# A change to a kernel

A Trainium2 kernel in raw Bass. Each change is traced through the code before it is run; then its result is given, and at the end why.

## The inputs

From the reference program:

~~~python
D_MODEL = 1024
BATCH = 1
SEQ = 2048
DEPTH = 1
CHUNK = 64
ROPE_THETA = 10000.0
EPS = 1e-6
NEG_INF = -1e30
ATT_HEAD_DIM = 64
ATT_WIDTH = D_MODEL // 2
ATT_HEADS = ATT_WIDTH // ATT_HEAD_DIM
ATT_KV_HEADS = ATT_HEADS // 4
ATT_GROUP = ATT_HEADS // ATT_KV_HEADS
KV_WIDTH = ATT_KV_HEADS * ATT_HEAD_DIM
WINDOW = 128
WINDOW_CHUNKS = WINDOW // CHUNK
WIN_KEYS = WINDOW_CHUNKS * CHUNK
HGRN_WIDTH = D_MODEL - ATT_WIDTH
HGRN_EXPAND = 128
HGRN_HEADS = HGRN_WIDTH // HGRN_EXPAND
HGRN_HEAD_K = HGRN_EXPAND
HGRN_HEAD_V = HGRN_WIDTH // HGRN_HEADS
D_MIX = ATT_WIDTH + HGRN_WIDTH
_IN_SIZES = (ATT_WIDTH, KV_WIDTH, KV_WIDTH, ATT_WIDTH,
             HGRN_WIDTH, HGRN_WIDTH, HGRN_WIDTH, HGRN_WIDTH)
P_IN = int(sum(_IN_SIZES))
SPLIT_POINTS = tuple(int(v) for v in np.cumsum(_IN_SIZES)[:-1])
kernel_name = "hybrid_swa_sink_hgrn2_block"
_drawn_inputs = setup_inputs
def setup_inputs(seed: int = 0) -> dict:
    key = jax.random.key(seed)
    ks = jax.random.split(key, 8)
    x = jax.random.normal(ks[0], (BATCH, SEQ, D_MODEL), jnp.float32)
    w_norm_pre = 1.0 + 0.01 * jax.random.normal(ks[1], (DEPTH, D_MODEL), jnp.float32)
    w_in = jax.random.normal(ks[2], (DEPTH, D_MODEL, P_IN), jnp.float32) * D_MODEL ** -0.5
    attn_sinks = 0.5 * jax.random.normal(ks[3], (DEPTH, ATT_HEADS), jnp.float32)
    hgrn_lb = 0.1 * jax.random.normal(ks[4], (DEPTH + 1, HGRN_WIDTH), jnp.float32)
    hgrn_norm = 1.0 + 0.01 * jax.random.normal(ks[5], (DEPTH, HGRN_HEAD_V), jnp.float32)
    w_out = jax.random.normal(ks[6], (DEPTH, D_MIX, D_MODEL), jnp.float32) * D_MIX ** -0.5
    w_norm_post = 1.0 + 0.01 * jax.random.normal(ks[7], (DEPTH, D_MODEL), jnp.float32)
    return {"x": x, "w_norm_pre": w_norm_pre, "w_in": w_in, "attn_sinks": attn_sinks,
            "hgrn_lb": hgrn_lb, "hgrn_norm": hgrn_norm, "w_out": w_out,
            "w_norm_post": w_norm_post}
def setup_inputs(seed=0):
    import zlib
    import numpy as np
    out = dict(_drawn_inputs(seed))
    spreads = {}
    factors = {'w_norm_pre': 3.397, 'attn_sinks': 64.0, 'hgrn_norm': 37.797, 'w_norm_post': 46.243}
    for name, (base, spread) in spreads.items():
        noise = np.random.default_rng([zlib.crc32(name.encode()), seed]).standard_normal(out[name].shape)
        drawn = base * np.exp(spread * noise) if base else spread * noise
        out[name] = __import__('jax').numpy.asarray(drawn.astype(out[name].dtype))
    for name, factor in factors.items():
        out[name] = (out[name] * factor).astype(out[name].dtype)
    return out
~~~

## The kernel

This version passes the check below. Parts that the changes do not touch are left out, as marked.

~~~python
import math
from contextlib import ExitStack
import numpy as np
import concourse.bass as bass
from concourse import mybir
FP32 = mybir.dt.float32
FP32R = mybir.dt.float32r
INT32 = mybir.dt.int32
ALU = mybir.AluOpType
ACT = mybir.ActivationFunctionType
AX = mybir.AxisListType
P = 128
SEQ, D_MODEL = 2048, 1024
N = 512
TILES = SEQ // N
KT = D_MODEL // P
CHUNK = 64
CHUNKS = N // CHUNK
PAIRS = N // P
HEADS = 4
QT = 4
EPS = 1e-6
NEG_INF = -1e30
SCALE = 0.125
ROPE_THETA = 10000.0
K_TILE, V_TILE = 0, 1
Q0, Z0 = 2, 2 + QT
H0 = Z0 + QT
OUT0 = H0 + 4 * HEADS
WT = OUT0 + KT
ROPE_TILES = [K_TILE] + [Q0 + j for j in range(QT)]
RAW_SLOTS = 4
SPLIT_SLOT = [s for r in (4, 4, 4, 4, 4, 4, 4, 3, 3) for s in range(r)]
FAST = 2
T_TILES = 8
B11, B21, B12, B22 = OUT0, OUT0 + 2, OUT0 + 4, OUT0 + 6
T1, T3, T2, T4 = WT, WT + 2, WT + 4, WT + 6
P1A, P1B, P7A, P7B, P2A, P6A, P4A, P2B, P6B, P4B, P5A, P5B, P3A, P3B = range(OUT0, OUT0 + 14)
FAST_ROWS = [B11, B11 + 1, T3, T3 + 1, B21, T2, T4, B21 + 1, T2 + 1, T4 + 1, T1, T1 + 1, B22, B22 + 1]
FAST_WT = OUT0 + len(FAST_ROWS)
SPLIT_SLOT = SPLIT_SLOT * FAST + [w % 4 for w in range(FAST_WT)] * (TILES - FAST)
assert WT == 34 and OUT0 == 26 and FAST_WT % 4 == 0 and FAST == 2
UNITS = [(w, k, i) for w, ks in ((P1A, (0, 1)), (P1B, (2, 3)), (P7A, (0, 1)), (P7B, (2, 3)), (P2A, (0, 1)), (P6A, (0, 1)), (P4A, (0, 1)))
         for k in ks for i in range(2)]
UNITS += [(w, k, i) for w in (P2B, P6B, P4B) for k in (2, 3) for i in range(2)]
UNITS += [(P5A, k, i) for k in (0, 1) for i in range(2)] + [(P5B, k, i) for i in range(2) for k in (2, 3)]
UNITS += [(w, k, i) for i in range(2) for w, ks in ((P3A, (0, 1)), (P3B, (2, 3))) for k in ks]
S1, S2, S4 = range(3)
def index(t, w):
    return t * WT + w if t < FAST else FAST * WT + (t - FAST) * FAST_WT + w
def where(i):
    t, w = divmod(i, WT)
    return (t, w) if t < FAST else (FAST + (i - FAST * WT) // FAST_WT, (i - FAST * WT) % FAST_WT)
def tiles_of(t):
    return WT if t < FAST else FAST_WT
def rows_of(t, w):
    return FAST_ROWS[w - OUT0] if t >= FAST and w >= OUT0 else w
SCORES0 = Z0 + 2
PAIR0 = H0 + 3
XSQ = [s for s in range(PAIR0 + 3, OUT0) if (s - 1 - H0) % 4 != 0][:KT]
MIXA = {SCORES0 + CHUNKS + 4: (0, 1), SCORES0 + CHUNKS + 5: (2, 3)}
H_PARTS = {OUT0 + 1: (0, 1, 2), OUT0 + 2: (3, 4, 5), OUT0 + 3: (6, 7)}
XSUM = 2
V_TURN = SCORES0
V_PLACE = tuple(range(V_TILE + 1, V_TILE + 5))
STORES = ((2, (0, 1), 2), (3, (0,), 3), (3, (1,), 4), (0, (0, 1), 6), (1, (0, 1), 8))
LAST_STORES = STORES[:-1] + ((1, (0,), 7), (1, (1,), 8))
PLAIN_STORES = ((0, (0, 1), 1, 1), (1, (0, 1), 3, 0), (2, (0, 1), 4, 2), (3, (0,), 5, 0), (3, (1,), 6, 0))
SUMS_IN = (FAST - 1, H0 + 8), (FAST, 5)
SUMS_OUT = ((FAST - 1, WT - 2, 0), (FAST, 0, 2)), ((FAST, H0, 0), (FAST, H0 + 2, 2))
SUMS_AT = 5
RES_AT = ((WT - 3, WT - 1),) * FAST + ((None, None),) * (TILES - FAST - 1) + ((H0, H0 + 1),)
def forget(h):
    return H0 + 4 * h
def query(h):
    return H0 + 4 * h + 1
def value(h):
    return H0 + 4 * h + 2
def gate(h):
    return H0 + 4 * h + 3
def out_step(h):
    return gate(h) + (4 if h < HEADS - 1 else 2)
def before(i):
    return next((j for j in range(i - 1, -1, -1) if SPLIT_SLOT[j] == SPLIT_SLOT[i]), None)
def split_at(s):
    return [w for w in (s + 2, s + 3) if w - s == (2 if w % WT in (0, 1, 2, 31, 32, 33) else 3)]
def splits(t, s):
    return [t * WT + w for w in split_at(s) if 3 < t * WT + w < FRESH]
LATE = 6
FRESH = WT + LATE
DVE_LOW = range(4, FRESH)
FIRST_SPLIT = 2
ENTRY = [(w, k - lag, part) for first, last in ((0, 2), (2, 4), (4, 6), (6, 8)) for w in (K_TILE, V_TILE)
         for k in range(first, last + 1) for lag, part in ((0, 0), (1, 1), (1, 2)) if first <= k - lag < last]
Y_POOL = (0, 2)
P_STEP = SCORES0 + 2 * PAIRS - 1
DVE_TURN = 1
FILL = {1: 1, 2: 1}
class Count:
    def __init__(self, sem, per_tile, early=None):
        early = per_tile if early is None else early
        self.sem, self.sizes, self.per_tile = sem, [early] * FAST + [per_tile] * (TILES - FAST), max(early, per_tile)
    def start(self, engine):
        engine.sem_inc(self.sem, self.per_tile)
    def after(self, tile, i):
        assert -self.per_tile <= i < self.sizes[tile]
        return self.per_tile + (sum(self.sizes[:tile]) if tile >= 0 else tile * self.per_tile) + i + 1
def hybrid_block(nc, x, x_rows, weights, cos, sin, vectors, w_post, squares, out, kept):
    ctx = ExitStack()
    with ctx:
        def sb(name, shape, dt=FP32):
            return ctx.enter_context(nc.sbuf_tensor(name, [P] + shape, dt))
        def sem(name):
            return ctx.enter_context(nc.semaphore(name))
        raw_at = (nc.sbuf_base + 31) // 32 * 32
        sb("raw_area", [6, KT, P])
        w_raw = nc.alloc_sbuf_tensor_at("w_raw", [P, RAW_SLOTS, KT, P], FP32, offset=raw_at)
        s_hi, s_lo = (nc.alloc_sbuf_tensor_at(n, [P, 3, QT, 2 * P], FP32R, offset=raw_at + i * 12 * QT * 2 * P)
                      for i, n in enumerate(("s_hi", "s_lo")))
        x_in = sb("x_in", [KT, N])
        h_hi, h_lo = sb("h_hi", [KT, N], FP32R), sb("h_lo", [KT, N], FP32R)
        mix_hi, mix_lo = sb("mix_hi", [KT, N], FP32R), sb("mix_lo", [KT, N], FP32R)
        w_hi, w_lo = (sb(n, [max(SPLIT_SLOT) + 1, KT, P], FP32R) for n in ("w_hi", "w_lo"))
        q_gate = sb("q_gate", [2 * QT, N])
        queries = q_gate[:, 0:QT, :].rearrange("p q n -> p (q n)").rearrange(
            "p (h c j n) -> p h c j n", h=2, c=CHUNKS, j=2)
        p_flip = q_gate[:, 0:2, :].rearrange("p q (b n) -> p (q b) n", n=P)
        k_t = sb("k_t", [2, PAIRS + 1, CHUNK])
        k_slots = k_t[:, :, :, :].rearrange("p s i n -> p (s i) n")
        v_t = sb("v_t", [N])
        cos_t, sin_t = sb("cos_t", [N]), sb("sin_t", [N])
        f_a, f_b, f_c, f_d = (sb(f"f_{c}", [N]) for c in "abcd")
        g_a, g_b = sb("g_a", [N]), sb("g_b", [N])
        q_even, k_mid = sb("q_even", [N]), sb("k_mid", [N])
        q_mid = (q_even, v_t)
        v_r, z_r, h_mix = sb("v_r", [N]), sb("z_r", [N]), sb("h_mix", [N])
        probs_at = (nc.sbuf_base + 31) // 32 * 32
        probs = sb("probs", [8, P])
        probs_t = sb("probs_t", [8, P])
        t_probs = nc.alloc_sbuf_tensor_at("t_probs", [P, 2, 2, N], FP32R, offset=probs_at)
        t_more = nc.alloc_sbuf_tensor_at("t_more", [P, 2, 2, N], FP32R, offset=raw_at + 4 * RAW_SLOTS * KT * P)
        v_win = sb("v_win", [CHUNKS, P])
        kv_tok = sb("kv_tok", [2, N])
        v_spare = probs[:, PAIRS:, :].rearrange("p q n -> p (q n)")
        a_t = sb("a_t", [N])
        carry = sb("carry", [HEADS, P])
        read_state = sb("read_state", [PAIRS, P])
        x_sq, x_acc, x_scale = sb("x_sq", [N]), sb("x_acc", [N]), sb("x_scale", [N])
        reset = sb("reset", [N])
        ones_r = sb("ones_r", [P], FP32R)
        ones = ones_r[:, :].bitcast(FP32)
        sq_in = sb("sq_in", [2, P])
        ident = sq_in[:, 0, :]
        causal = sq_in[:, 1, :].bitcast(INT32)
        w_post_t = sb("w_post_t", [2, N])
        vec = sb("vec", [KT + 1 + 2 * HEADS + 8])
        w_pre, w_head = vec[:, 0:KT], vec[:, KT:KT + 1]
        lb_in, sink_in = vec[:, KT + 1:KT + 1 + 2 * HEADS], vec[:, KT + 1 + 2 * HEADS:]
        bounds = sb("bounds", [5 * HEADS])
        lb, lb_rest = bounds[:, 0:HEADS], bounds[:, HEADS:2 * HEADS]
        lb_e, lb_m = bounds[:, 2 * HEADS:4 * HEADS], bounds[:, 4 * HEADS:]
        sink8 = sb("sink8", [8])
        g_mid = sb("g_mid", [PAIRS])
        to_mid, to_end = sb("to_mid", [2, PAIRS]), sb("to_end", [2, PAIRS])
        to_next = sb("to_next", [PAIRS - 1])
        s_stats = sb("s_stats", [5, 8])
        top, s_max, s_sum, s_inv, sink_d = (s_stats[:, i, :] for i in range(5))
        o_sq, o_scale = v_r, v_r
        o_sq_hi, o_sq_lo = mix_hi[:, KT - 1, :], mix_lo[:, KT - 1, :]
        pair_state = probs[:, 0:PAIRS, :]
        a11, a21 = q_gate[:, QT:, 0:2 * P], q_gate[:, QT:, 2 * P:]
        s3 = q_gate[:, 0:2, :].rearrange("p q (k n) -> p (q k) n", k=2)
        s_tmp = q_gate[:, 2:4, :].rearrange("p q (k n) -> p (q k) n", k=2)[:, 0:3, :]
        p1 = [probs_t[:, 4 * i:4 * i + 4, :].rearrange("p b n -> p (b n)") for i in range(2)]
        u2 = [f_a[:, :], f_b[:, :]]
        u4 = [probs[:, 4 * i:4 * i + 4, :].rearrange("p b n -> p (b n)") for i in range(2)]
        t_hi = [t_more[:, 0, :, :], t_probs[:, 1, :, :], t_more[:, 1, :, :], t_probs[:, 0, :, :]], \
               [mix[:, 2 * i:2 * i + 2, :] for mix in (mix_hi, mix_lo) for i in range(2)]
        y_stats = sb("y_stats", [16])
        y_sq, y_bias, y_scale = y_stats[:, 0:8], y_stats[:, 8:12], y_stats[:, 12:16]
        eps = sb("eps", [1])
        bank = [ctx.enter_context(nc.psum_tensor(f"bank{i}", [P, N], FP32)) for i in range(4)]
        head_b = bank[3]
        score_b, turn_b = (ctx.enter_context(nc.psum_tensor(n, [P, 2, N], FP32)) for n in ("score_b", "turn_b"))
        sum_b, att_o, value_b, out_b = turn_b[:, 0, :], turn_b[:, 0, :], turn_b[:, 1, :], turn_b[:, 1, :]
        def acc(w):
            return bank[w % 4 if w <= query(0) else w % 3]
        y_bank = (score_b[:, 0, :], bank[2], bank[0], bank[1]), (turn_b[:, 0, :], score_b[:, 1, :], turn_b[:, 1, :], head_b)
        x_bank, w_bank = (score_b[:, 0, :], turn_b[:, 0, :]), (bank[2], bank[1])
        y_pair, v_bank = (bank[0], head_b), (turn_b[:, 1, :], score_b[:, 1, :])
        x_quarter = [sem(f"x_quarter{k}") for k in range(0, KT, 2)]
        tables_loaded, x_head = sem("tables_loaded"), sem("x_head")
        w_loaded = [sem(f"w_loaded{i}") for i in range(RAW_SLOTS)]
        w_half = [sem(f"w_half{i}") for i in range(2)]
        hi_half, lo_half = ([sem(f"{n}_half{i}") for i in range(2)] for n in ("hi", "lo"))
        w_saved = [sem(f"w_saved{i}") for i in range(max(SPLIT_SLOT) + 1)]
        w_ready = [sem(f"w_ready{i}") for i in range(max(SPLIT_SLOT) + 1)]
        res_loaded = sem("res_loaded")
        stored = [sem(f"stored{i}") for i in range(2)]
        def count(name, per_tile):
            return Count(sem(name), per_tile)
        tile_done = Count(sem("tile_done"), FAST_WT, WT - 2)
        half_done = Count(sem("half_done"), 3, 0)
        x_summed, y_done, values_turned = count("x_summed", 1), count("y_done", 8), count("values_turned", 1)
        scored, turned, weighed = (count(n, PAIRS) for n in ("scored", "turned", "weighed"))
        kv_turned, a_done, u_done = (count(n, HEADS) for n in ("kv_turned", "a_done", "u_done"))
        o_done, o_summed = count("o_done", HEADS), count("o_summed", HEADS)
        hi_split, swapped = count("hi_split", WT), count("swapped", len(ROPE_TILES))
        gate_ln, gate_sig = (count(n, QT + HEADS) for n in ("gate_ln", "gate_sig"))
        f_ln, f_sig, f_log, f_exp = (count(n, HEADS) for n in ("f_ln", "f_sig", "f_log", "f_exp"))
        p_exp, p_turned, v_win_ready = count("p_exp", PAIRS), count("p_turned", PAIRS), count("v_win_ready", 1)
        kv_ready, o_squared, o_rstd = (count(n, HEADS) for n in ("kv_ready", "o_squared", "o_rstd"))
        mixa_hi, mixh_hi = count("mixa_hi", QT), count("mixh_hi", HEADS)
        x_squared, h_hi_done = count("x_squared", KT), count("h_hi_done", KT)
        y_squared, x_rstd, y_rstd = count("y_squared", 8), count("x_rstd", 1), count("y_rstd", 4)
        act_step = count("act_step", 2 * (QT + HEADS) + 2 * HEADS + HEADS + 1 + 4)
        tile_read = count("tile_read", OUT0)
        roped = count("roped", len(ROPE_TILES))
        gate_arg = count("gate_arg", QT + HEADS)
        f_gate, f_scan = count("f_gate", HEADS), count("f_scan", HEADS)
        a_masked, state_done, carried, o_gated, head_mixed = (count(n, HEADS) for n in ("a_masked", "state_done", "carried", "o_gated", "head_mixed"))
        m_sub, gated = (count(n, PAIRS) for n in ("m_sub", "gated"))
        h_lo_done = count("h_lo_done", KT)
        gate_done = count("gate_done", QT + HEADS)
# ... lines 225 to 231 left out
        t_raw, t_sum, t_high, t_low, t_saved = (sem(n) for n in ("t_raw", "t_sum", "t_high", "t_low", "t_saved"))
        lo_split = count("lo_split", WT)
        k_mid_done, o_low = count("k_mid_done", HEADS), count("o_low", HEADS)
        p_normed = count("p_normed", PAIRS)
# ... lines 236 to 241 left out
        pool_setup = sem("pool_setup")
        def gate_log(t, i):
            return score_b[:, 0, :] if t >= FAST and i == QT + 2 else g_a[:, :]
        def forget_log(t, h):
            return turn_b[:, 0, :] if t >= FAST and h >= 2 else f_a[:, :]
        def forget_gate(t, h):
            return turn_b[:, 0, :] if t >= FAST and h >= 2 else f_b[:, :]
        def loaded(sems, uses, tile, i, n=1):
            return (sems, tile * (16 * n * uses) + 16 * n * (i + 1))
        def wait_raw(engine, i):
            engine.wait_ge(w_loaded[i % RAW_SLOTS], 16 * (i // RAW_SLOTS + 1))
        def uses(slot, start, end):
            return SPLIT_SLOT[start:end].count(slot)
        def wait_saved(engine, i):
            slot = SPLIT_SLOT[i]
            engine.wait_ge(w_saved[slot], 32 * uses(slot, LATE, min(i, FRESH)))
        def wait_slot(engine, i):
            if before(i) is None:
                return
            tile, v = where(before(i))
            if tile >= FAST:
                engine.wait_ge(tile_done.sem, tile_done.after(tile, v))
            elif v in (OUT0 + 3, WT - 1):
                engine.wait_ge(y_done.sem, y_done.after(tile, 3 if v == OUT0 + 3 else 7))
            else:
                engine.wait_ge(tile_done.sem, tile_done.after(tile, v - (v > OUT0 + 3)))
        def wait_split(engine, tile, w):
            slot, i = SPLIT_SLOT[index(tile, w)], index(tile, w)
            if i < FRESH:
                engine.wait_ge(lo_split.sem, lo_split.after(tile, w))
            else:
                engine.wait_ge(w_ready[slot], 32 * uses(slot, FRESH, i + 1))
        def v_tok(t, h):
            return v_spare if t >= DVE_TURN and h % 2 else kv_tok[:, 1, :]
        def blocks_done(t, h):
            return (t - DVE_TURN) * HEADS + h + 1
        def square(ap, i, j):
            return by_pair(ap)[32 * i:32 * i + 32, :, 32 * j:32 * j + 32]
        def state_pairs(t):
            return PAIRS if t + 1 < TILES else PAIRS - 1
        def chunk(c, n=1):
            return slice(c * CHUNK, (c + n) * CHUNK)
        def by_pair(ap):
            return ap.rearrange("p (q n) -> p q n", q=PAIRS)
        def pair(p):
            return slice(p * P, (p + 1) * P)
        block = ctx.enter_context(nc.Block())
        @block.sync
        def _(sp):
            def load_x(tile, k):
                if k == 0:
                    sp.wait_ge(h_lo_done.sem, h_lo_done.after(tile - 1, -1))
                    sp.wait_ge(x_squared.sem, x_squared.after(tile - 1, -1))
                    sp.wait_ge(finished.sem, finished.after(tile - 2, -1))
                    sp.wait_ge(finished_pool.sem, finished_pool.after(tile - 2, -1))
                sp.dma_start(x_in[:, k:k + 2, :],
                             x[bass.ts(tile, P), k * N:(k + 2) * N].rearrange("p (k n) -> p k n", n=N)).then_inc(x_quarter[k // 2], 16)
            def load_raw(i):
                if i >= RAW_SLOTS:
                    sp.wait_ge(lo_split.sem, lo_split.after(0, 0) + i - RAW_SLOTS)
                w, slot = i % WT, i % RAW_SLOTS
                sp.dma_start(w_raw[:, slot, :, :],
                             weights[w * P:(w + 1) * P, :].rearrange("p (k m) -> p k m", k=KT)).then_inc(w_loaded[slot], 16)
            def save_split(i):
                w, slot = i % WT, SPLIT_SLOT[i]
                sp.wait_ge(lo_split.sem, lo_split.after(0, 0) + i)
                for part, rows in ((w_hi, kept[0]), (w_lo, kept[1])):
                    sp.dma_start(rows[w * P:(w + 1) * P, :].rearrange("p (k m) -> p k m", k=KT),
                                 part[:, slot, :, :].bitcast(FP32)).then_inc(w_saved[slot], 16)
            def load_split(tile, w):
                slot, row = SPLIT_SLOT[index(tile, w)], rows_of(tile, w)
                wait_slot(sp, index(tile, w))
                wait_saved(sp, index(tile, w))
                if w == P7A and tile == FAST:
                    sp.wait_ge(t_saved, 16 * 2 * T_TILES)
                for part, rows in ((w_hi, kept[0]), (w_lo, kept[1])):
                    sp.dma_start(part[:, slot, :, :].bitcast(FP32),
                                 rows[row * P:(row + 1) * P, :].rearrange("p (k m) -> p k m", k=KT)).then_inc(w_ready[slot], 16)
            def load_sums(j):
                if j == 0:
                    sp.wait_ge(lo_split.sem, lo_split.after(0, 0) + FRESH - 1)
                else:
                    sp.wait_ge(t_saved, 16 * T_TILES)
                for r, w in enumerate((B11, B21, B12, B22)):
                    sp.dma_start(w_raw[:, r, :, :], weights[(w + j) * P:(w + j + 1) * P, :].rearrange("p (k m) -> p k m", k=KT)).then_inc(t_raw, 16)
            def save_sums(j, first):
                sp.wait_ge(t_high, 4 * j + first + 2)
                sp.wait_ge(t_low, 4 * j + first + 2)
                for r, w in ((0, T1), (2, T3)) if first == 0 else ((3, T2), (1, T4)):
                    rows = slice((w + j) * P, (w + j + 1) * P)
                    sp.dma_start(kept[0][rows, :].rearrange("p (k m) -> p k m", k=2), t_hi[j][r].bitcast(FP32)).then_inc(t_saved, 16)
                    sp.dma_start(kept[1][rows, :].rearrange("p (k m) -> p k m", k=KT), w_raw[:, r, :, :]).then_inc(t_saved, 16)
            def store_y(t, stores):
                for b, cols, pieces in stores:
                    sp.wait_ge(finished.sem, finished.after(t, pieces - 1))
                    sp.dma_start(out[bass.ds(t * N + b * P, P), cols[0] * N:(cols[-1] + 1) * N].rearrange("p (h n) -> p h n", n=N),
                                 q_gate[:, 2 * b + cols[0]:2 * b + cols[-1] + 1, :]).then_inc(stored[b // 2], 16)
            def load_tables(t):
                sp.wait_ge(roped.sem, roped.after(t - 1, -1))
                sp.dma_start(cos_t[:, :], cos[bass.ts(t, P), :]).then_inc(tables_loaded, 16)
                sp.dma_start(sin_t[:, :], sin[bass.ts(t, P), :]).then_inc(tables_loaded, 16)
            def load_residual(t, half):
                k = half * KT // 2
                if t + 1 < TILES:
                    sp.wait_ge(h_lo_done.sem, h_lo_done.after(t + 1, k + KT // 2 - 1))
                else:
                    sp.wait_ge(h_lo_done.sem, h_lo_done.after(t, -1))
                    sp.wait_ge(x_squared.sem, x_squared.after(t, -1))
                    sp.wait_ge(finished.sem, finished.after(t - 1, -1))
                    sp.wait_ge(finished_pool.sem, finished_pool.after(t - 1, -1))
                sp.dma_start(x_in[:, k:k + KT // 2, :].rearrange("p (b h) n -> p b (h n)", h=2),
                             x_rows[bass.ds(t * N + half * 2 * P, 2 * P), :].rearrange("(b p) f -> p b f", p=P)).then_inc(res_loaded, 16)
            def load_half(w, half):
                k = slice(half * KT // 2, (half + 1) * KT // 2)
                sp.dma_start(w_raw[:, w, k, :], weights[w * P:(w + 1) * P, half * KT // 2 * P:(half + 1) * KT // 2 * P].rearrange(
                    "p (k m) -> p k m", m=P)).then_inc(w_half[w] if half == 0 else w_loaded[w], 16)
            def load_first_x(k):
                sp.dma_start(x_in[:, k:k + 2, :], x[0:P, k * N:(k + 2) * N].rearrange("p (k n) -> p k n", n=N)).then_inc(x_quarter[k // 2], 16)
            sp.dma_start(x_in[:, 0, :], x[0:P, 0:N]).then_inc(x_head, 16)
            sp.dma_start(vec[:, :], vectors).then_inc(vec_loaded, 16)
            load_half(K_TILE, 0)
            sp.dma_start(x_in[:, 1, :], x[0:P, N:2 * N]).then_inc(x_quarter[0], 16)
            load_half(V_TILE, 0)
            load_first_x(2)
            load_half(K_TILE, 1)
            load_first_x(4)
            load_half(V_TILE, 1)
            load_first_x(6)
            for t in range(TILES):
                for w in range(tiles_of(t)):
                    i = index(t, w)
                    if FIRST_SPLIT <= i < FRESH:
                        load_raw(i)
                    if LATE + RAW_SLOTS <= i <= FRESH:
                        save_split(i - RAW_SLOTS)
                    if i == FRESH + 1:
                        for late in range(FRESH + 1 - RAW_SLOTS, FRESH):
                            save_split(late)
                    if i >= FRESH:
                        load_split(t, w)
                    if t == 0 and w == RAW_SLOTS:
                        load_tables(0)
                    if w - H0 in range(0, KT, 2) and t + 1 < TILES:
                        load_x(t + 1, w - H0)
                    if w == OUT0 and t + 1 < TILES:
                        load_tables(t + 1)
                    if (t, w) in SUMS_IN:
                        load_sums(SUMS_IN.index((t, w)))
                    for j in range(2):
                        for first in (0, 2):
                            if (t, w, first) in SUMS_OUT[j]:
                                save_sums(j, first)
                    if w == 1 and t > FAST:
                        load_residual(t - 1, 0)
                        load_residual(t - 1, 1)
                    if w == RAW_SLOTS - 1 and t > FAST:
                        store_y(t - 1, STORES)
                    if w == RES_AT[t][0]:
                        load_residual(t, 0)
                    if w == RES_AT[t][1]:
                        load_residual(t, 1)
            store_y(TILES - 1, LAST_STORES)
            sp.wait_ge(stored[0], 32 * TILES + 48)
            sp.wait_ge(stored[1], 48 * TILES + 32)
        @block.tensor
        def _(pe):
            for c in (tile_done, half_done, x_summed, y_done, values_turned, scored, turned, weighed, kv_turned, a_done, u_done, o_done, o_summed):
                c.start(pe)
            def sum_x(tile):
                if tile <= FAST:
                    pe.wait_ge(y_read.sem, y_read.after(tile, -4))
                else:
                    pe.wait_ge(y_posted.sem, y_posted.after(tile, -1))
                if tile:
                    pe.wait_ge(x_low, tile)
                    pe.matmul(sum_b, ones_r[:, :], mix_hi[:, 0, :], start=True, stop=False, skip_group_check=True)
                    pe.matmul(sum_b, ones_r[:, :], mix_lo[:, 0, :], start=False, stop=True,
                              skip_group_check=True).then_inc(x_summed.sem, 1)
                    return
                pe.wait_ge(x_added.sem, x_added.after(tile, KT - 2))
                pe.matmul(sum_b, ones, x_acc[:, :], start=True, stop=True).then_inc(x_summed.sem, 1)
            def products(t, w, m, last):
                k, part = m // 3, m % 3
                s = SPLIT_SLOT[index(t, w)]
                stationary, moving = ((w_hi, h_hi), (w_lo, h_hi), (w_hi, h_lo))[part]
                mm = pe.matmul(acc(w)[:, :], stationary[:, s, k, :], moving[:, k, :],
                               start=(m == 0), stop=(m == 3 * KT - 1), skip_group_check=True)
                if last:
                    mm.then_inc(tile_done.sem, 1)
            def out_product(t, half, k, b, part):
                w = OUT0 + 4 * half + k // 2
                mix, weight = ((mix_hi, w_hi), (mix_lo, w_hi), (mix_hi, w_lo))[part]
                mm = pe.matmul(y_bank[half][b][:, :], mix[:, k, b * P:(b + 1) * P],
                               weight[:, SPLIT_SLOT[index(t, w)], (k % 2) * 4:(k % 2) * 4 + 4, :].rearrange("p a m -> p (a m)"),
                               start=(k == 0 and part == 0), stop=(k == KT - 1 and part == 2), skip_group_check=True)
                if k == KT - 1 and part == 2:
                    mm.then_inc(y_done.sem, 1)
                return mm
            def scores(t, q):
                if q == 0:
                    pe.wait_ge(roped.sem, roped.after(t, QT))
                    if t <= FAST:
                        pe.wait_ge(y_read.sem, y_read.after(t, -1))
                    else:
                        pe.wait_ge(y_posted.sem, y_posted.after(t, -2))
                        pe.wait_ge(y_took.sem, y_took.after(t, -1))
                else:
                    pe.wait_ge(m_sub.sem, m_sub.after(t, q - 1))
                for h in range(HEADS):
                    if gate(h) + 1 == SCORES0 + 2 * q and t < DVE_TURN:
                        pe.wait_ge(kv_ready.sem, kv_ready.after(t, h))
                for odd in range(2):
                    for hp in range(2):
                        for g in range(2):
                            half = slice(64 * g, 64 * g + 64)
                            mm = pe.matmul(score_b[:, g, pair(2 * odd + hp)],
                                           queries[half, hp, 2 * q + odd, :, :].rearrange("p j n -> p (j n)"),
                                           k_slots[half, q:q + PAIRS + odd + 1:PAIRS + odd, :], start=True, stop=True)
                mm.then_inc(scored.sem, 1)
            def turn(t, q):
                pe.wait_ge(gated.sem, gated.after(t, q - 1))
                pe.wait_ge(p_normed.sem, p_normed.after(t, q))
                if q == 0:
                    pe.wait_ge(v_win_ready.sem, v_win_ready.after(t, 0))
                for b in range(8):
                    for j in range(2):
                        half = slice(64 * j, 64 * j + 64)
                        mm = pe.transpose(turn_b[:, j, chunk(b)], probs[half, b, :], ident[half, half])
                mm.then_inc(turned.sem, 1)
            def weigh(t, q):
                pe.wait_ge(p_turned.sem, p_turned.after(t, q))
                if q == PAIRS - 1 and t >= DVE_TURN:
                    pe.wait_ge(gated.sem, gated.after(t, q - 1))
                for odd in range(2):
                    for g in range(2):
                        i = 4 * g + 2 * odd
                        mm = pe.matmul(att_o[64 * g:64 * g + 64, 2 * P * odd:2 * P * (odd + 1)], v_win[:, 2 * q + odd, 64 * g:64 * g + 64],
                                       probs_t[:, i:i + 2, :].rearrange("p h n -> p (h n)"), start=True, stop=True)
                mm.then_inc(weighed.sem, 1)
            def turn_values(t):
                pe.wait_ge(tile_read.sem, tile_read.after(t, V_TILE))
                pe.wait_ge(y_read.sem, y_read.after(t, -2))
                for p in range(PAIRS):
                    mm = pe.transpose(value_b[:, pair(p)], v_t[:, pair(p)], ident)
                mm.then_inc(values_turned.sem, 1)
            def turn_head(t, h):
                pe.wait_ge(m_sub.sem, m_sub.after(t, PAIRS - 1 if gate(h) >= SCORES0 + CHUNKS else (gate(h) - SCORES0) // 2))
                pe.wait_ge(o_rstd.sem, o_rstd.after(t, h - 2))
                for a, src in enumerate((k_mid, v_r)):
                    for p in range(PAIRS):
                        for j in range(2):
                            half = slice(64 * j, 64 * j + 64)
                            mm = pe.transpose(score_b[:, j, chunk(PAIRS * a + p)], src[half, pair(p)], ident[half, half])
                mm.then_inc(kv_turned.sem, 1)
            def head_scores(t, h):
                pe.wait_ge(k_mid_done.sem, k_mid_done.after(t, h))
                pe.wait_ge(tile_read.sem, tile_read.after(t, value(h)))
                if t < DVE_TURN:
                    turn_head(t, h)
                if t + 1 < TILES or h == 0:
                    pe.wait_ge(carried.sem, carried.after(t, h - 1))
                else:
                    pe.wait_ge(state_done.sem, state_done.after(t, h - 1))
                for p in range(PAIRS):
                    mm = pe.matmul(head_b[:, pair(p)], k_mid[:, pair(p)], q_mid[h % 2][:, pair(p)], start=True, stop=True)
                mm.then_inc(a_done.sem, 1)
            def head_states(t, h):
                pe.wait_ge(kv_ready.sem, kv_ready.after(t, h))
                if t >= DVE_TURN:
                    pe.wait_ge(k_blocks, blocks_done(t, h))
                pe.wait_ge(a_masked.sem, a_masked.after(t, h))
                for p in range(state_pairs(t)):
                    mm = pe.matmul(head_b[:, pair(p)], kv_tok[:, 0, pair(p)], v_tok(t, h)[:, pair(p)], start=True, stop=True)
                mm.then_inc(u_done.sem, 1)
            def head_out(t, h):
                pe.wait_ge(state_done.sem, state_done.after(t, h))
# ... lines 518 to 526 left out
            def head_sum(t, h):
                pe.wait_ge(o_low.sem, o_low.after(t, h))
                if t >= DVE_TURN:
                    pe.wait_ge(m_sub.sem, m_sub.after(t, PAIRS - 1))
                    pe.wait_ge(o_rstd.sem, o_rstd.after(t, h - 1))
                pe.matmul(score_b[:, 1, :], ones_r[:, :], o_sq_hi, start=True, stop=False, skip_group_check=True)
                pe.matmul(score_b[:, 1, :], ones_r[:, :], o_sq_lo, start=False, stop=True,
                          skip_group_check=True).then_inc(o_summed.sem, 1)
            def scores_at(t, h):
                if h == 0:
                    return (gate(0), 14) if t < DVE_TURN else (gate(0) + 1, 4)
                return gate(h), (14, 20, 12, 16)[h] if t else (14, 16, 18, 18)[h]
# ... lines 539 to 595 left out
            def unit_waits(t, n, w, k, i):
# ... lines 597 to 607 left out
                if (w, k, i) == (P2A, 0, 1):
                    if t + 1 < TILES:
                        pe.wait_ge(carried.sem, carried.after(t, HEADS - 1))
                    else:
# ... lines 612 to 627 left out
            def unit(t, w, k, i):
# ... lines 629 to 638 left out
                into = w_bank if w in (P7A, P7B) else y_pair if w in (P2A, P2B) else v_bank if w in (P4A, P4B) else x_bank
                slot, half = SPLIT_SLOT[index(t, w)], slice(4 * (k % 2), 4 * (k % 2) + 4)
                for part in range(3):
                    mix, weight = ((hi, w_hi), (lo, w_hi), (hi, w_lo))[part]
# ... lines 643 to 657 left out
            for i in range(6):
                pe.matmul(head_b[:, 0:P], ones, ones, start=True, stop=True)
            for t in range(TILES):
                if t == 0:
                    for w, k, part in ENTRY:
# ... lines 663 to 697 left out
        def _(act):
# ... lines 699 to 703 left out
            def then(tile, instruction):
                instruction.then_inc(act_step.sem, 1)
                act.wait_ge(act_step.sem, act_step.after(tile, links[0]))
                links[0] += 1
            def split_hi(i):
                wait_slot(act, i)
                wait_saved(act, i)
                wait_raw(act, i)
                act.activation(w_hi[:, SPLIT_SLOT[i], :, :], w_raw[:, i % RAW_SLOTS, :, :], ACT.Copy).then_inc(hi_split.sem, 1)
            def log1p_exp(tile, src, dst):
                then(tile, act.activation(dst, src, ACT.Abs))
                then(tile, act.activation(dst, dst, ACT.Exp, scale=-1.0))
                return act.activation(dst, dst, ACT.Ln, bias=1.0)
            def gate_first(t, i):
                act.wait_ge(tile_read.sem, tile_read.after(t, Z0 + i if i < QT else gate(i - QT)))
                act.wait_ge(gate_done.sem, gate_done.after(t, i - 1))
                log1p_exp(t, g_b[:, :], gate_log(t, i)).then_inc(gate_ln.sem, 1)
            def gate_second(t, i):
                act.wait_ge(gate_arg.sem, gate_arg.after(t, i))
                act.activation(g_a[:, :], g_a[:, :], ACT.Exp).then_inc(gate_sig.sem, 1)
            def exp_scores(t, q):
                act.wait_ge(m_sub.sem, m_sub.after(t, q))
                act.activation(sink_d[:, :], sink_d[:, :], ACT.Exp, scale=SCALE)
                act.activation(probs[:, :, :], probs[:, :, :], ACT.Exp, scale=SCALE).then_inc(p_exp.sem, 1)
            def place_probs(t, first, last):
                act.wait_ge(turned.sem, turned.after(t, PAIRS - 1))
                act.wait_ge(weighed.sem, weighed.after(t, PAIRS - 2))
                for n in range(first, last):
                    i, j = slice(n // 4 * 32, n // 4 * 32 + 32), slice(n % 4 * 32, n % 4 * 32 + 32)
                    copy = act.activation(probs_t[j, :, i], p_flip[i, :, j], ACT.Copy)
                if last == 16:
                    copy.then_inc(p_turned.sem, 1)
            def place_values(t, h):
                act.wait_ge(v_blocks, blocks_done(t, h))
                act.wait_ge(o_done.sem, o_done.after(t, h - 2))
                for i in range(4):
                    for j in range(4):
                        copy = act.activation(square(v_tok(t, h), j, i), square(f_d[:, :], i, j), ACT.Copy)
                copy.then_inc(kv_ready.sem, 1)
            def rstd(tile, src, dst, width, bias=eps[:, :]):
                then(tile, act.activation(dst, src, ACT.Ln, scale=1.0 / width, bias=bias))
                return act.activation(dst, dst, ACT.Exp, scale=-0.5)
            def square_x(tile, k):
                act.wait_ge(x_quarter[k // 2], 16 * (tile + 1))
                if k:
                    act.wait_ge(x_added.sem, x_added.after(tile, k - 2))
                dst = x_acc if k == 0 else x_sq
                act.activation(dst[:, :], x_in[:, k, :], ACT.Square).then_inc(x_squared.sem, 1)
            def round_h(tile, k):
                act.activation(h_hi[:, k, :], x_in[:, k, :], ACT.Copy, scale=w_pre[:, k:k + 1]).then_inc(h_hi_done.sem, 1)
            def square_y(t, half, b):
                i = 4 * half + b
                act.wait_ge(y_done.sem, y_done.after(t, i))
                act.wait_ge(y_squared.sem, y_squared.after(t, i - 1))
                act.activation(f_c[:, :], y_bank[half][b][:, :], ACT.Square, accum_out=y_sq[:, i:i + 1]).then_inc(y_squared.sem, 1)
            def keep(t, i, src, dst):
                act.activation(dst, src, ACT.Copy).then_inc(y_kept.sem, 1)
            def square_fast(t, i, src, column):
                act.wait_ge(y_squared.sem, y_squared.after(t, i - 1))
                act.activation(f_c[:, :], src, ACT.Square, accum_out=y_sq[:, column:column + 1]).then_inc(y_squared.sem, 1)
            def scale_of(t, i, b):
                if i == 0:
                    act.wait_ge(y_biased.sem, y_biased.after(t, 0))
                act.wait_ge(y_squared.sem, y_squared.after(t, 4 + i))
                rstd(t, y_sq[:, 4 + b:5 + b], y_scale[:, b:b + 1], D_MODEL, y_bias[:, b:b + 1]).then_inc(y_rstd.sem, 1)
            def sums_high(k):
                act.wait_ge(t_sum, k + 1)
                if k == 4:
                    act.wait_ge(t_saved, 16 * T_TILES)
                r = (0, 2, 3, 1)[k % 4]
                act.activation(t_hi[k // 4][r], w_raw[:, r, :, :].rearrange("p k m -> p (k m)").rearrange("p (k n) -> p k n", k=2), ACT.Copy).then_inc(t_high, 1)
            act.wait_ge(vec_loaded, 16)
            act.wait_ge(x_head, 16)
            def first_hi(w, half):
                k = slice(half * KT // 2, (half + 1) * KT // 2)
                act.wait_ge(w_half[w] if half == 0 else w_loaded[w], 16)
                act.activation(w_hi[:, w, k, :], w_raw[:, w, k, :], ACT.Copy).then_inc(hi_half[w] if half == 0 else hi_split.sem, 1)
# ... lines 781 to 800 left out
            act.activation(lb_e[:, :], lb_e[:, :], ACT.Exp).then_inc(act_setup, 1)
            for t in range(TILES):
                links[0] = 0
                for s in range(WT):
                    q, odd = divmod(s - SCORES0, 2)
                    h, kind = divmod(s - 1 - H0, 4) if H0 < s <= OUT0 else (0, None)
                    z = s - 1 - Z0 if 0 <= s - 1 - Z0 < QT else None
                    if s == XSUM:
                        act.wait_ge(x_summed.sem, x_summed.after(t, 0))
                        rstd(t, sum_b, x_scale[:, :], D_MODEL).then_inc(x_rstd.sem, 1)
                    for k in H_PARTS.get(s, ()) if t + 1 < TILES else ():
                        round_h(t + 1, k)
                    if s == K_TILE + 1:
# ... lines 814 to 923 left out
                    for j in MIXA.get(s, ()) if t < FAST else ():
                        act.wait_ge(gated.sem, gated.after(t, PAIRS - 1))
                        act.activation(mix_hi[:, j, :], q_gate[:, QT + j, :], ACT.Copy).then_inc(mixa_hi.sem, 1)
                    if s in XSQ and t + 1 < TILES:
                        square_x(t + 1, XSQ.index(s))
                    if s == OUT0 + 4 and t < FAST:
# ... lines 930 to 940 left out
                else:
# ... lines 942 to 964 left out
                    scale_of(t, 3, 1)
                if t + 1 < TILES:
                    act.wait_ge(x_added.sem, x_added.after(t + 1, KT - 2))
                    act.activation(mix_hi[:, 0, :], x_acc[:, :], ACT.Copy).then_inc(x_high, 1)
# ... lines 969 to 978 left out
        def _(dve):
# ... lines 980 to 984 left out
            def then(tile, instruction):
                instruction.then_inc(dve_step.sem, 1)
                dve.wait_ge(dve_step.sem, dve_step.after(tile, links[0]))
                links[0] += 1
            def low_h(tile, k):
                dve.wait_ge(h_hi_done.sem, h_hi_done.after(tile, k))
                dve.scalar_tensor_tensor(h_lo[:, k, :], x_in[:, k, :], w_pre[:, k:k + 1], h_hi[:, k, :],
                                         ALU.mult, ALU.subtract).then_inc(h_lo_done.sem, 1)
            def split_lo(i):
                dve.wait_ge(hi_split.sem, hi_split.after(0, 0) + i)
                if i in (DVE_LOW.start, DVE_LOW.stop):
                    dve.wait_ge(lo_split.sem, lo_split.after(0, 0) + i - 1)
                s = SPLIT_SLOT[i]
                dve.tensor_tensor(w_lo[:, s, :, :], w_raw[:, i % RAW_SLOTS, :, :], w_hi[:, s, :, :], ALU.subtract).then_inc(lo_split.sem, 1)
            dve.memset(ones, 1.0).then_inc(dve_setup, 1)
            dve.memset(by_pair(reset[:, :])[:, :, 1:P], 1.0)
# ... lines 1001 to 1003 left out
            def first_lo(w, half):
                k = slice(half * KT // 2, (half + 1) * KT // 2)
                dve.wait_ge(*((hi_half[w], 1) if half == 0 else (hi_split.sem, hi_split.after(0, w))))
                dve.tensor_tensor(w_lo[:, w, k, :], w_raw[:, w, k, :], w_hi[:, w, k, :],
                                  ALU.subtract).then_inc(lo_half[w] if half == 0 else lo_split.sem, 1)
# ... lines 1009 to 1042 left out
            def per_chunk(ap):
                return ap.rearrange("p (c n) -> p c n", n=CHUNK)
# ... lines 1045 to 1063 left out
            def gate_scale(t, w, i):
                dve.wait_ge(tile_done.sem, tile_done.after(t, w))
                dve.wait_ge(gate_done.sem, gate_done.after(t, i - 1))
                dve.tensor_tensor(g_b[:, :], acc(w)[:, :], x_scale[:, :], ALU.mult).then_inc(tile_read.sem, 1)
            def gate_first(t, i):
                dve.wait_ge(gate_ln.sem, gate_ln.after(t, i))
                dve.scalar_tensor_tensor(g_a[:, :], g_b[:, :], 0.0, gate_log(t, i), ALU.min, ALU.subtract).then_inc(gate_arg.sem, 1)
            def gate_second(t, i, dst):
                dve.wait_ge(gate_sig.sem, gate_sig.after(t, i))
                if i < QT:
                    dve.tensor_tensor(dst, g_b[:, :], g_a[:, :], ALU.mult).then_inc(gate_done.sem, 1)
                else:
                    dve.scalar_tensor_tensor(dst, g_b[:, :], w_head, g_a[:, :], ALU.mult, ALU.mult).then_inc(gate_done.sem, 1)
            def mask_head(t, h):
                dve.wait_ge(a_done.sem, a_done.after(t, h))
                if t:
                    dve.tensor_scalar(read_state[:, 0, :], carry[:, h, :], to_mid[:, h % 2, 0:1], None, ALU.mult)
                dve.copy_predicated(by_pair(a_t[:, :]), causal.unsqueeze(1).broadcast_to([P, PAIRS, P]),
                                    by_pair(head_b[:, :])).then_inc(a_masked.sem, 1)
            def carry_head(t, h):
# ... lines 1084 to 1087 left out
                for p in range(1, PAIRS):
# ... lines 1089 to 1095 left out
                    if p < state_pairs(t):
                        then(t, follows)
                if t + 1 < TILES:
                    dve.tensor_scalar(carry[:, h, :], pair_state[:, PAIRS - 1, :], to_end[:, h % 2, PAIRS - 1:], None, ALU.mult).then_inc(carried.sem, 1)
            def turn_keys(t, h):
                dve.wait_ge(k_mid_done.sem, k_mid_done.after(t, h))
                dve.wait_ge(u_done.sem, u_done.after(t, h - 1))
                for i in range(4):
                    for j in range(4):
                        last = dve.transpose(square(kv_tok[:, 0, :], j, i), square(k_mid[:, :], i, j))
                last.then_inc(k_blocks, 1)
            def gate_head(t, h):
                dve.wait_ge(gate_done.sem, gate_done.after(t, QT + h))
                dve.wait_ge(o_squared.sem, o_squared.after(t, h))
                dve.wait_ge(mixh_lo.sem, mixh_lo.after(t, h - 1))
                if t >= FAST:
                    dve.wait_ge(s_made.sem, s_made.after(t, h - 1))
                dve.tensor_tensor(h_mix[:, :], out_b, z_r[:, :], ALU.mult).then_inc(o_gated.sem, 1)
            def mix_head(t, h):
                dve.wait_ge(o_rstd.sem, o_rstd.after(t, h))
                dve.wait_ge(o_gated.sem, o_gated.after(t, h))
                dve.tensor_tensor(h_mix[:, :], h_mix[:, :], o_scale[:, :], ALU.mult).then_inc(head_mixed.sem, 1)
# ... lines 1118 to 1149 left out
            def copy_y(t, half, b):
                dve.wait_ge(y_squared.sem, y_squared.after(t, 4 * half + b))
                dve.tensor_tensor(q_gate[:, 2 * b + half, :], y_bank[half][b][:, :], w_post_t[:, half, :], ALU.mult).then_inc(y_read.sem, 1)
            def sum_head(t, h):
                dve.wait_ge(head_mixed.sem, head_mixed.after(t, h))
                dve.wait_ge(s_low.sem, s_low.after(t, h - 1))
                dve.tensor_tensor(s_tmp[:, S2, :], h_mix[:, 2 * P:], s3[:, h, :], ALU.subtract).then_inc(s_step, 1)
                dve.tensor_tensor(s_tmp[:, S1, :], h_mix[:, 2 * P:], a21[:, h, :], ALU.add)
                dve.wait_ge(s_step, (t - FAST) * HEADS + h + 1)
                dve.tensor_tensor(s_tmp[:, S4, :], h_mix[:, 0:2 * P], s_tmp[:, S2, :], ALU.subtract).then_inc(s_made.sem, 1)
# ... lines 1160 to 1172 left out
            def took(t, i, dst, a, b):
                dve.tensor_tensor(dst, a, b, ALU.add).then_inc(y_took.sem, 1)
            def post(t, i, src, b, half):
                dve.tensor_tensor(q_gate[:, 2 * b + half, :], src, w_post_t[:, half, :], ALU.mult).then_inc(y_posted.sem, 1)
            def finish_y(t, b, half):
                y = q_gate[:, 2 * b + half, :]
                dve.scalar_tensor_tensor(y, y, y_scale[:, b:b + 1], x_in[:, 2 * b + half, :], ALU.mult, ALU.add).then_inc(finished.sem, 1)
            def post_last(t, i):
                dve.wait_ge(y_squared.sem, y_squared.after(t, 6 + i))
                post(t, 6 + i, x_bank[i], i, 1)
            def out_fast(t):
# ... lines 1184 to 1207 left out
                for i in range(2):
                    dve.wait_ge(y_took.sem, y_took.after(t, 6 + i))
                    post(t, 4 + i, u4[i], 2 + i, 1)
                if t + 1 < TILES:
                    for i in range(2):
                        post_last(t, i)
# ... lines 1214 to 1216 left out
                for i, b in enumerate((2, 3, 0, 1)):
                    if t + 1 == TILES and b < 2:
                        post_last(t, b)
                    dve.wait_ge(y_rstd.sem, y_rstd.after(t, i))
                    finish_y(t, b, 0)
                    dve.wait_ge(y_posted.sem, y_posted.after(t, (6, 7, 4, 5)[b]))
                    finish_y(t, b, 1)
            for t in range(TILES):
                links[0] = 0
                for s in range(WT):
                    q, odd = divmod(s - SCORES0, 2)
                    h_of, kind = divmod(s - 1 - H0, 4) if H0 < s <= OUT0 else (0, None)
                    if kind == 3:
                        mask_head(t, h_of)
# ... lines 1231 to 1261 left out
                    if kind == 2:
# ... lines 1263 to 1275 left out
                        for i in splits(t, s - 1) if t == 0 else ():
                            split_lo(i)
                    for k in H_PARTS.get(s, ()) if t + 1 < TILES else ():
                        low_h(t + 1, k)
                    if not odd and 0 <= q < PAIRS:
# ... lines 1281 to 1355 left out
                for b in range(4):
                    if b == 3 and t + 1 < TILES:
                        dve.wait_ge(x_high, t + 1)
                        dve.tensor_tensor(mix_lo[:, 0, :], x_acc[:, :], mix_hi[:, 0, :], ALU.subtract).then_inc(x_low, 1)
# ... lines 1360 to 1368 left out
        def _(pool):
# ... lines 1370 to 1372 left out
            def split_lo(i):
                pool.wait_ge(hi_split.sem, hi_split.after(0, 0) + i)
                if i in (DVE_LOW.start, DVE_LOW.stop):
                    pool.wait_ge(lo_split.sem, lo_split.after(0, 0) + i - 1)
                s = SPLIT_SLOT[i]
                pool.tensor_tensor(w_lo[:, s, :, :], w_raw[:, i % RAW_SLOTS, :, :], w_hi[:, s, :, :], ALU.subtract).then_inc(lo_split.sem, 1)
            def add_x(tile, k):
                pool.wait_ge(x_squared.sem, x_squared.after(tile, k))
                pool.wait_ge(x_added.sem, x_added.after(tile, k - 2))
                pool.tensor_tensor(x_acc[:, :], x_acc[:, :], x_sq[:, :], ALU.add).then_inc(x_added.sem, 1)
# ... lines 1383 to 1387 left out
            pool.wait_ge(lo_split.sem, lo_split.after(0, 3))
            for t in range(TILES):
                for s in range(WT):
                    q, odd = divmod(s - SCORES0, 2)
                    h_of, kind = divmod(s - 1 - H0, 4) if H0 < s <= OUT0 else (0, None)
                    for h in range(HEADS):
                        if s == out_step(h) + 1:
                            pool.wait_ge(o_squared.sem, o_squared.after(t, h))
                            pool.tensor_tensor(o_sq_lo, o_sq[:, :], o_sq_hi, ALU.subtract).then_inc(o_low.sem, 1)
                    if s - 1 in XSQ[1:] and t + 1 < TILES:
                        add_x(t + 1, XSQ.index(s - 1))
                    if t >= FAST and s - 1 in MIXA:
# ... lines 1400 to 1440 left out
def rope_tables():
    half = 32
    inv = np.float32(ROPE_THETA) ** (-np.arange(half, dtype=np.float32) / np.float32(half))
    angle = inv[:, None] * np.arange(SEQ, dtype=np.float32)[None, :]
    cos, sin = np.cos(angle), np.sin(angle)
    cos, sin = np.concatenate([cos] * 4, axis=0), np.concatenate([-sin, sin, -sin, sin], axis=0)
    tiled = lambda a: np.ascontiguousarray(a.reshape(P, TILES, N).transpose(1, 0, 2).reshape(TILES * P, N), dtype=np.float32)
    return tiled(cos), tiled(sin)
def kernel(x, w_norm_pre, w_in, attn_sinks, hgrn_lb, hgrn_norm, w_out, w_norm_post):
    import concourse.bacc as bacc
    from concourse.bass_utils import run_bass_kernel_spmd
    x = np.asarray(x)
    by_tile = x[0].reshape(TILES, N, KT, P).transpose(0, 3, 2, 1).reshape(TILES * P, KT * N)
    cos, sin = rope_tables()
    by_partition = lambda v: np.asarray(v).reshape(-1, P).T
# ... lines 1456 to 1468 left out
    aps = [nc.dram_tensor(name, a.shape, FP32, kind="ExternalInput").ap() for name, a in arrays.items()]
    out = nc.dram_tensor("out", (SEQ, D_MODEL), FP32, kind="ExternalOutput").ap()
    kept = [nc.dram_tensor(f"kept_{part}", ((WT + T_TILES) * P, KT * P), FP32, kind="Internal").ap() for part in ("hi", "lo")]
# ... lines 1472 to 1475 left out
~~~

## The check

Each version is built for the chip and then run in the instruction-level simulator with its race detector on. The run must end, and the outputs must be finite and agree with the reference within bounds. A version can fail by a data race, a semaphore race, a deadlock, NaN or inf, wrong values, a read of memory that it has not written, or a refusal by the build. The simulator fills memory that was never written with NaN and refuses most reads of bytes that still belong to an earlier tile.

## Change 1, to the kernel above

~~~diff
--- before.py
+++ after.py
@@ -38,7 +38,7 @@
 P1A, P1B, P7A, P7B, P2A, P6A, P4A, P2B, P6B, P4B, P5A, P5B, P3A, P3B = range(OUT0, OUT0 + 14)
 FAST_ROWS = [B11, B11 + 1, T3, T3 + 1, B21, T2, T4, B21 + 1, T2 + 1, T4 + 1, T1, T1 + 1, B22, B22 + 1]
 FAST_WT = OUT0 + len(FAST_ROWS)
-SPLIT_SLOT = SPLIT_SLOT * FAST + [w % 4 for w in range(FAST_WT)] * (TILES - FAST)
+SPLIT_SLOT += [w % 4 for w in range(WT)] + [(WT + w) % 4 for w in range(FAST_WT)] * (TILES - FAST)
 assert WT == 34 and OUT0 == 26 and FAST_WT % 4 == 0 and FAST == 2
 UNITS = [(w, k, i) for w, ks in ((P1A, (0, 1)), (P1B, (2, 3)), (P7A, (0, 1)), (P7B, (2, 3)), (P2A, (0, 1)), (P6A, (0, 1)), (P4A, (0, 1)))
          for k in ks for i in range(2)]
@@ -67,7 +67,7 @@
 LAST_STORES = STORES[:-1] + ((1, (0,), 7), (1, (1,), 8))
 PLAIN_STORES = ((0, (0, 1), 1, 1), (1, (0, 1), 3, 0), (2, (0, 1), 4, 2), (3, (0,), 5, 0), (3, (1,), 6, 0))
 SUMS_IN = (FAST - 1, H0 + 8), (FAST, 5)
-SUMS_OUT = ((FAST - 1, WT - 2, 0), (FAST, 0, 2)), ((FAST, H0, 0), (FAST, H0 + 2, 2))
+SUMS_OUT = ((FAST, 0, 0), (FAST, 1, 2)), ((FAST, H0, 0), (FAST, H0 + 2, 2))
 SUMS_AT = 5
 RES_AT = ((WT - 3, WT - 1),) * FAST + ((None, None),) * (TILES - FAST - 1) + ((H0, H0 + 1),)
 def forget(h):
@@ -86,7 +86,7 @@
     return [w for w in (s + 2, s + 3) if w - s == (2 if w % WT in (0, 1, 2, 31, 32, 33) else 3)]
 def splits(t, s):
     return [t * WT + w for w in split_at(s) if 3 < t * WT + w < FRESH]
-LATE = 6
+LATE = 2
 FRESH = WT + LATE
 DVE_LOW = range(4, FRESH)
 FIRST_SPLIT = 2
~~~

### Trace

1. Hunks in order.
   - Hunk 1 rebuilds `SPLIT_SLOT`. Tile 0 keeps its 34 entries, tile 1 becomes `w % 4`, and tiles 2 and 3 become `(34 + w) % 4`. It touches the slots of `w_hi`, `w_lo`, `w_saved` and `w_ready`.
   - Hunk 2 moves the first pair of `SUMS_OUT` to (2, 0, 0) and (2, 1, 2). It touches `save_sums`, `t_high`, `t_low` and `t_saved`.
   - Hunk 3 sets `LATE` to 2, so `FRESH` is 36 instead of 40. It touches `load_raw`, `save_split`, `load_split`, `wait_saved`, `wait_split` and `DVE_LOW`.

2. Slots. The list built from (4 seven times, 3, 3) gives w 0..27 as w % 4, then 28→0, 29→1, 30→2, 31→0, 32→1, 33→2. The new tile 1 gives 0→0, 1→1, 2→2, 3→3, ..., 31→3, 32→0, 33→1. Tile 2 starts at slot 2. Length is 34 + 34 + 80 = 148, as before, and the largest slot is still 3, so no buffer or semaphore list changes size.

3. Is every kept row still written? `save_split` is called with i - 4 for 6 <= i <= 36, which saves splits 2..32. At i = 37 the loop `range(FRESH + 1 - RAW_SLOTS, FRESH)` saves 33, 34, 35. Rows are `i % WT`, so 2..33 come from tile 0 and 0, 1 from splits 34 and 35. All 34 rows are covered.

4. Row against slot: `load_split` waits on the slot it overwrites, not the slot its row was saved from. Tile 1 row 31 now loads into slot 3 but was saved from slot 0. Is that row's DRAM write ordered? The load at i = 38 (w = 4, slot 0) makes the same SP stream wait for `32 * uses(0, 2, 36)`, which includes split 31's save. SP would issue the later load of row 31 only after that, so this question closes, provided SP gets there.

5. Boundary before the first reload. For split 34 (slot 0), Activation calls `wait_saved`, whose count is `uses(0, 2, 34)`, ending with split 31. Save 31 is issued at i = 35, before any reload. For split 35 (slot 1) the last counted use is split 32, whose save is issued at i = 36 ahead of `load_split`. Both saves wait only for lower splits in `lo_split`, so neither forms a cycle by itself.

6. The first reload is i = 36, that is t = 1, w = 2, slot 2. SP order in that trip: `if LATE + RAW_SLOTS <= i <= FRESH: save_split(i - RAW_SLOTS)` issues save 32; `if i == FRESH + 1` is false; `if i >= FRESH: load_split(t, w)` runs. Inside it, `wait_slot` has `before(36)` = 33, which asks for `y_done.after(0, 7)`, tile 0's last output product. Then `wait_saved(sp, 36)` runs.

7. What value does that wait need? `engine.wait_ge(w_saved[slot], 32 * uses(slot, LATE, min(i, FRESH)))` is `uses(2, 2, 36)`. Slot 2 is held by splits 2, 6, 10, 14, 18, 22, 26, 30 and 33: nine, so the wait is for 288. Saves issued by then reach split 32; those of slot 2 are 2, 6, ..., 30: eight, each `.then_inc(w_saved[slot], 16)` twice, 256 in all. Split 33's save is issued only at i = 37, on the same SP stream, behind this wait. 256 never becomes 288.

8. Does the old code meet the same shape? There `FRESH` is 40 and the first reload is i = 40, slot 2. `uses(2, 6, 40)` ends with split 36, whose save is issued in that same trip before the load. Splits 37, 38, 39, saved one trip later, hold slots 3, 0, 1. The wait is met. With the new cut the three delayed saves are 33, 34, 35 with slots 2, 0, 1, and the tile 0 tail of three-slot rounds puts slot 2 among them. The count is therefore a real mismatch, not a convention of the passing code.

9. Could another increment of `w_saved[2]` help? In the printed lines only `save_split` increments it, and each call is on SP. The left-out `weight_tiles` cannot advance SP's own stream. PE needs `w_ready[2]` for split 36 (`wait_split`, since 36 >= `FRESH`), and that DMA follows the blocked wait, so tile 1's third projection has no weights and downstream engines stop too.

10. Remaining places. `DVE_LOW` becomes range(4, 36), and its stop value 36 is not split. `SUMS_OUT` now comes after `SUMS_IN` (1, 18), but both trips lie beyond the blocked SP instruction. `load_sums(0)` would wait for split 35, as `FRESH - 1` says; it is never reached.

11. Weighing: the row and slot mismatch of step 4 is closed by later SP waits. The SP self-wait of step 7 is certain on every schedule and is met before the moved sums. No earlier fault appears in the printed lines. The forecast is a deadlock at tile 1, w = 2, with SP waiting for `w_saved[2]` to reach 288 while the save that would supply the last 32 stands behind it.

Verdict before the run: it deadlocks (chance of passing: 3 in 100).

### Result

The version deadlocked.

~~~text
DeadlockException: Deadlock detected!
simulate(): machine quiescent with 10 timeline(s) still parked — deadlock:
  Core 0: SP waits for an instruction of its own.
  Core 0: SP is stuck at I-246 (DMACopy, kernel.py:318): w_saved2 (Sem118) is 256 and must be >= 288. SP I-249 (DMACopy, kernel.py:309) would add 16, but comes 2 instructions after this wait, on the same engine; 1 more instruction would add to it.
  Core 0: PL is stuck at I-9626 (TensorTensor, kernel.py:1396): o_squared (Sem152) is 8 and must be >= 9. ACT I-6171 (Activation, kernel.py:893) would add 1, but comes 154 instructions after I-5957, where ACT is stuck; 11 more instructions would add to it.
  Core 0: PE is stuck at I-2120 (EventSemaphore, just before kernel.py:417): w_ready2 (Sem122) is 0 and must be >= 32. SP I-246 (DMACopy, kernel.py:318) would add 16, but SP is stuck at it; 55 more instructions would add to it.
  Core 0: ACT is stuck at I-5957 (Activation, kernel.py:744): x_summed (Sem129) is 2 and must be >= 3. PE I-2123 (Matmult, kernel.py:418) would add 1, but comes 3 instructions after I-2120, where PE is stuck; 2 more instructions would add to it.
  Core 0: DVE is stuck at I-7861 (TensorTensor, kernel.
~~~

## Trying a fix

Steps 6 and 7 found this: SP's load of split 36 needs w_saved2 at 288, holds 256, and split 33's save stands behind it. A repair must issue all three late saves before the first reload. Moving the `FRESH + 1` trigger to `FRESH` keeps `LATE = 2` and the full wait.

~~~diff
--- before.py
+++ after.py
@@ -375,5 +375,5 @@
                     if LATE + RAW_SLOTS <= i <= FRESH:
                         save_split(i - RAW_SLOTS)
-                    if i == FRESH + 1:
+                    if i == FRESH:
                         for late in range(FRESH + 1 - RAW_SLOTS, FRESH):
                             save_split(late)
~~~

At i = 36 SP now issues saves 32 to 35, then `load_split`; slot 2 gets nine saves, 288. The saves wait only for `lo_split` up to split 35, and none of those splits needs reload 36. Rows 0 and 1 are still saved once. The remaining risk is the moved `SUMS_OUT`, which the deadlock hid: left-out lines might wait for `t_saved` earlier. The printed order still puts both save pairs before `load_sums(1)`, so a pass is expected. Chance of passing: 83 in 100.

The patched version passed the check.

The run confirms that no self-wait is left and that the moved `SUMS_OUT` passes in the simulator; the patched version was not run on a chip. The patch cures the fault but adds more order than needed. "A repair must issue all three late saves before the first reload" is false: load 36 counts only slot 2, so split 33's save suffices. That load now also stands behind the `lo_split` waits of splits 34 and 35.

## Why change 1 failed

The deciding rule is code arithmetic plus SP's program order: a save that a reload's wait counts has to be issued earlier on SP. Slots 0 and 1 are first reloaded at i = 38 and 39. Before the change, late splits 37, 38, 39 held slots 3, 0, 1, and split 36 was saved before load 40. A chip would hang too: the Trainium skill on DMA puts semaphore waits on the issuing sequencer.

The trace in hindsight. The forecast was right, and step 7 decided it.

The counts that hold on recounting are length 148 in step 2, saves 2 to 32 and then 33 to 35 in step 3, `before(36)` = 33 in step 6, and the old late slots in step 8.

Step 9 relied on PE's wait for split 36; the report of `w_ready2` at 0, needing 32, bears it out. The patched version leaves the change's own lines in place, moved `SUMS_OUT` included, and passes, so in the simulator the trips that step 10 left unreached are now run through.

To carry over. When a change moves the point where a queue switches from saving slots to reloading them, or remaps the slots, count for the first reloads how many saves of that slot the wait requires and how many that same queue has already issued.
